# A change to a kernel

A Trainium2 kernel in raw Bass. Each change is traced through the code before it is run; then its result is given, and at the end why.

## The inputs

From the reference program:

~~~python
D_MODEL = 1024
BATCH = 1
SEQ = 1024
DEPTH = 1
MEM_LEN = 256
N_MLSTM_HEADS = 4
MLSTM_HEAD_DIM = 128
MLSTM_WIDTH = N_MLSTM_HEADS * MLSTM_HEAD_DIM
CONV_WIDTH = 4
MLSTM_CHUNK = 128
N_DIFF_HEADS = 4
DIFF_QK_DIM = 64
DIFF_V_DIM = 2 * DIFF_QK_DIM
DIFF_WIDTH = N_DIFF_HEADS * DIFF_V_DIM
Q_BLOCK = 128
N_MEM_HEADS = 4
MEM_HEAD_DIM = 128
MEM_WIDTH = N_MEM_HEADS * MEM_HEAD_DIM
MIX_WIDTH = MLSTM_WIDTH + DIFF_WIDTH + MEM_WIDTH
IN_WIDTHS = (MLSTM_WIDTH, MLSTM_WIDTH, MLSTM_WIDTH,
             2 * N_DIFF_HEADS * DIFF_QK_DIM, 2 * N_DIFF_HEADS * DIFF_QK_DIM, DIFF_WIDTH, DIFF_WIDTH,
             MEM_WIDTH, MEM_WIDTH)
IN_WIDTH = 4608
NORM_EPS = 1e-6
_first_inputs = first_inputs
_narrow_inputs = first_inputs
CHUNK = 64
LEFT_CHUNKS = 8
BAND = (LEFT_CHUNKS + 1) * CHUNK
ATT_HEADS = 8
ATT_HEAD_DIM = 64
ATT_WIDTH = ATT_HEADS * ATT_HEAD_DIM
MAX_REL_DIST = 128
SGU_CHUNK = 128
SGU_GROUPS = 4
SGU_WIDTH = 512
SGU_GROUP_DIM = SGU_WIDTH // SGU_GROUPS
def setup_inputs(seed=0):
    out = dict(first_inputs(seed))
    for name, value in second_inputs(seed + 1).items():
        if name != "x":
            out[name + "_2"] = value
    for name, value in third_inputs(seed + 2).items():
        if name != "x":
            out[name + "_3"] = value
    return out
def setup_inputs(seed=0):
    import zlib
    import numpy as np
    out = dict(_drawn_inputs(seed))
    spreads = {}
    factors = {}
    for name, (base, spread) in spreads.items():
        noise = np.random.default_rng([zlib.crc32(name.encode()), seed]).standard_normal(out[name].shape)
        drawn = base * np.exp(spread * noise) if base else spread * noise
        out[name] = __import__('jax').numpy.asarray(drawn.astype(out[name].dtype))
    for name, factor in factors.items():
        out[name] = (out[name] * factor).astype(out[name].dtype)
    return out
~~~

## The kernel

This version passes the check below. Parts that the changes do not touch are left out, as marked.

~~~python
import math
from contextlib import ExitStack
import concourse.bass as bass
from concourse import mybir
from concourse.alu_op_type import AluOpType as ALU
F32 = mybir.dt.float32
F32R = mybir.dt.float32r
ACT = mybir.ActivationFunctionType
AX = mybir.AxisListType.X
P = 128
D = 1024
KB = D // P
T = 1024
NT = T // P
HALF = 512
BANK = 512
QUAD = 4 * BANK
TILES = 16
# ... lines 19 to 26 left out
SPAN = 640
FF2 = 22
FF3 = 32
META = 16
LW = T + META
# ... lines 32 to 35 left out
def plan(blocks):
    tiles, where = [], {}
    slot = quad = 0
# ... lines 39 to 88 left out
def param_columns():
    at = 0
    for name, n in (("norm_g", 8), ("conv_w", 16), ("conv_b", 4), ("mnorm_g", 4), ("skip_m", 4), ("dnorm_g", 4),
# ... lines 92 to 96 left out
                    ("w_if", 12 * 36), ("ident", 128), ("ones", 128), ("mask_ts", 128), ("mask_qk", 128), ("eps", 1)):
# ... lines 98 to 104 left out
    def step(self, ins):
        ins.then_inc(self.sem, 1)
        self.n += 1
        return self.n
# ... lines 109 to 117 left out
def build(nc, xT, memT, stream, params, wqkv, sgu, bias2, lru_w, metaT, outT, o_scr, h_scr, blocks=(1, 2, 3)):
    TL, WH = plan(blocks)
    NSLOT = len(TL) // TILES
    with ExitStack() as ctx:
        sems = {}
        LATER = {"cc_first": ("c_scores", 8), "cc_hi": ("c_exp", 8), "cc_inv_kept": ("c_nm", 8), "cc_lo": ("c_p", 8),
                 "cc_moved": ("c_pt", 8), "cc_rdiag": ("c_ptk", 8), "cc_root": ("c_o", 8), "cc_rroot": ("c_oc", 8),
                 "cc_diag": ("ht_ready", 8), "cc_spread": ("pre_done", 8), "cc_var": ("hn_done", 8), "h3_done": ("d_ot", 8),
# ... lines 126 to 132 stand in the diff
            if n > 0:
                eng.wait_ge(*L(name, n))
        def S(name):
            if name in LATER:
                name = LATER[name][0]
            if name not in sems:
                sems[name] = ctx.enter_context(nc.semaphore(name))
            return sems[name]
        base = -(-nc.sbuf_base // 32) * 32
        def at(name, offset, shape, dt=F32):
            return nc.alloc_sbuf_tensor_at(name, shape, dt, offset=base + offset)
        ps = ctx.enter_context(nc.psum_tensor("ps", [P, 8 * BANK], F32))
# ... lines 145 to 147 left out
        X = 49152
        XHI = at("xhi", X, [P, KB, T], F32R)
        XLO = at("xlo", X + 32768, [P, KB, T], F32R)
        C = X + 66560
        PAR = at("par", C, [P, NPARAM])
        A = C + 8512
# ... lines 154 to 159 left out
        def par(name, j=0, n=1, rows=slice(0, P)):
            return PAR[rows, PARAMS[name][0] + j:PARAMS[name][0] + j + n]
        NCOL = small("norm_columns", [P, KB])
        H = at("h1", A, [P, KB, T])
        IDENT, ONES = par("ident", 0, P), par("ones", 0, P)
        EPSC = par("eps")
# ... lines 166 to 168 left out
        def free(quad):
            return S(f"quad_free{quad % 2}")
# ... lines 171 to 174 left out
        norm_counts = dict(sq=0, add=0, sum=0, root=0, recip=0, diag=0, inv=0, x=0, hi=0, lo=0)
        def norm_set(name, src, n, gain, scr, before, nb=KB, hi=None, lo=None, out=None, bank=0):
            N = dict(bank=QUAD * ((before + 1) % 2) + BANK * bank, src=src, n=n, gain=gain, nb=nb, hi=hi, lo=lo, out=out, before=dict(norm_counts),
# ... lines 178 to 180 left out
            cut = nb if hi else 0
            for step, k in (("sq", nb), ("add", nb - 1), ("sum", 1), ("root", 1), ("recip", 1), ("diag", 1),
                            ("inv", 1), ("x", applied), ("hi", cut), ("lo", cut)):
                norm_counts[step] += k
            return N
        def of(N, step, n):
            return S("norm_" + step), N["before"][step] + n
        def norm_square(act, N, b):
            if b >= 2:
                act.wait_ge(*of(N, "add", b - 1))
            dst = N["acc"][:, :] if b == 0 else N["sq"][:, b % 2, :]
            nc.scalar.activation(dst, N["src"](b), ACT.Square).then_inc(S("norm_sq"), 1)
# ... lines 193 to 202 left out
        def norm_sum(pe, N):
            pe.wait_ge(*of(N, "add", N["nb"] - 1))
            for j, w in norm_tiles(N):
                mm = nc.tensor.matmul(ps[0:w, N["bank"] + j:N["bank"] + j + 1], N["acc"][:, P * j:P * j + w],
                                      par("ones", 0, 1), start=True, stop=True)
            mm.then_inc(S("norm_sum"), 1)
            pe.wait_ge(*of(N, "diag", 1))
            for c in range(0, N["n"], HALF):
                w, rows = min(HALF, N["n"] - c), min(P, N["n"])
                mm = nc.tensor.matmul(ps[:, N["bank"] + c:N["bank"] + c + w], ONES[0:rows, :], N["diag"][0:rows, c:c + w],
                                      start=True, stop=True)
            mm.then_inc(S("norm_inv"), 1)
        def norm_root(act, N):
            act.wait_ge(*of(N, "sum", 1))
            tiles, rows = len(norm_tiles(N)), min(P, N["n"])
            nc.scalar.activation(NCOL[0:rows, 0:tiles], ps[0:rows, N["bank"]:N["bank"] + tiles], ACT.Sqrt, bias=EPSC[0:rows, :],
                                 scale=1.0 / (N["nb"] * P)).then_inc(S("norm_root"), 1)
        def norm_inv(dve, N):
            tiles, rows = len(norm_tiles(N)), min(P, N["n"])
            dve.wait_ge(*of(N, "root", 1))
            nc.vector.reciprocal(NCOL[0:rows, 0:tiles], NCOL[0:rows, 0:tiles]).then_inc(S("norm_recip"), 1)
# ... lines 224 to 230 left out
        def norm_apply(dve, N, following=None):
            inv = norm_inv(dve, N)
            for b in range(N["nb"] + 1):
                if b < N["nb"]:
                    dst = N["out"](b) if N["out"] else N["sq"][:, b % 2, :]
                    if not N["out"] and b >= 2:
                        dve.wait_ge(*of(N, "lo", b - 1))
# ... lines 238 to 241 left out
                if b >= 1 and not N["out"]:
                    dve.wait_ge(*of(N, "hi", b))
                    nc.vector.tensor_tensor(N["lo"](b - 1), N["sq"][:, (b - 1) % 2, :], N["hi"](b - 1).bitcast(F32),
                                            ALU.subtract).then_inc(S("norm_lo"), 1)
        def norm_hi(act, N):
            for b in range(N["nb"]):
                act.wait_ge(*of(N, "x", b + 1))
                nc.scalar.activation(N["hi"](b), N["sq"][:, b % 2, :], ACT.Copy).then_inc(S("norm_hi"), 1)
        def slot_start(pe, slot, loop):
            pe.wait_ge(split_done, up(slot + 1, loop))
# ... lines 252 to 255 left out
        def feature_tiles(pe, where, outs, ks, xhi, xlo, chunks=((0, HALF, 0), (HALF, HALF, BANK)), ready=None,
                          qloop=None, sloop=None, o_per_quad=2, before=None):
            slot, quad = where
            t = 0
            for o in range(outs):
# ... lines 261 to 263 left out
                c0 = QUAD * (q % 2) + 2 * BANK * (o % o_per_quad)
                for n, k in enumerate(ks):
# ... lines 266 to 268 left out
                    first = t % TILES == 0
# ... lines 270 to 274 left out
                    for m, (w, x) in enumerate(((w_hi, xhi), (w_hi, xlo), (w_lo, xhi))):
                        for a, width, c in chunks:
# ... lines 277 to 280 left out
                            first = False
# ... lines 282 to 284 left out
        def down_tiles(pe, where, n, ready, sloop, qloop):
            slot, quad = where
            order = [(o, k) for o in range(4) for k in range(n - 1)] + [(o, n - 1) for o in range(4)]
            order += [(o, k) for o in range(4, 8) for k in range(n)]
            for o, k in order:
# ... lines 290 to 292 left out
                c0 = QUAD * (q % 2) + 2 * BANK * (o % 2)
                t = o * n + k
                s, r = slot + t // TILES, (slot + t // TILES) % 2
                first = t % TILES == 0
# ... lines 297 to 301 left out
                for m, (w, x) in enumerate(((w_hi, hhi), (w_hi, hlo), (w_lo, hhi))):
                    for a, c in ((0, 0), (HALF, BANK)):
# ... lines 304 to 307 left out
                        first = False
                if k == n - 1 and o % 2 == 1:
                    mm.then_inc(quad_ready, 1)
        def token_tiles(pe, where, xhi, xlo, nt=NT):
            slot, quad = where
            for i in range(2):
# ... lines 314 to 316 left out
                first = s > 0
                for tt in range(nt):
# ... lines 319 to 322 left out
                    for kk in range(4):
# ... lines 324 to 326 left out
                        for m, (x, w) in enumerate(((xhi, w_hi), (xhi, w_lo), (xlo, w_hi))):
# ... lines 328 to 331 left out
                            first = False
# ... lines 333 to 375 left out
        if 1 in blocks:
            XS = at("x_in", A, [P, KB, T])
            NRM1 = norm_set("n1", lambda b: XS[:, b, :], T, lambda b: par("norm_g", b), A + 32768, WH["x_m"][1],
                            hi=lambda b: XHI[:, b, :], lo=lambda b: XLO[:, b, :])
            PR = at("pre", A, [P, 12, T])
            XCV = PR[:, 0:4, :]
            QT = at("q_t", A + 16384, [P, H1, T])
            KT = at("k_t", A + 32768, [P, H1, T])
            OSTG = at("o_staged", A + 16384, [P, NT, HALF])
# ... lines 385 to 407 left out
            GD = small("g_d", [P, 4])
            SM = small("soft", [P, 4, 8])
# ... lines 410 to 423 left out
            MXH = at("mem_hi", A + 57344, [P, KB, MEM], F32R)
            MXL = at("mem_lo", A + 65536, [P, KB, MEM], F32R)
            MS = at("mem_in", A + 73728, [P, KB, MEM])
            NRMM = norm_set("nm", lambda b: MS[:, b, :], MEM, lambda b: par("mem_norm_g", b), A + 81920, WH["mem_k"][1],
                            hi=lambda b: MXH[:, b, :], lo=lambda b: MXL[:, b, :])
# ... lines 429 to 455 left out
        def pe_block1(pe):
# ... lines 457 to 463 left out
            for n in range(13):
# ... lines 465 to 484 left out
                if n == 3:
                    for tt in range(NT):
                        wait(pe, S("vt_kept"), tt - 1)
# ... lines 488 to 491 left out
                        mm.then_inc(S("vt_ready"), 1)
# ... lines 493 to 500 left out
            for c in range(NT + 1):
                if c >= 1:
                    pe.wait_ge(S("pt_done"), c)
# ... lines 504 to 512 left out
                if c < NT:
# ... lines 514 to 520 left out
                    mm.then_inc(S("bc_ready"), 1)
# ... lines 522 to 529 left out
            slot, quad = WH["q_d"]
# ... lines 531 to 625 left out
        def act_block1(act):
# ... lines 627 to 642 left out
            for s in range(2):
                q = q0 + s
                act.wait_ge(quad_ready, q + 1)
                for ob in range(2):
                    dst = OSTG[:, 4 * s + 2 * ob:4 * s + 2 * ob + 2, :].rearrange("p t c -> p (t c)")
# ... lines 648 to 652 left out
            for n in range(12):
# ... lines 654 to 660 left out
                dst = KT[:, n % 2, :] if n < 4 else (QT if n < 8 else KT)[:, n % 4, :]
# ... lines 662 to 711 left out
            for i in range(n_steps + 3):
                if i < n_steps:
                    n = P * (STEPS[i][1] + 1)
                    for m, buf in enumerate((P0[i % 2], P1[i % 2])):
                        act.wait_ge(S("d_nm"), 2 * i + m + 1)
                        nc.scalar.activation(buf[:, 0:n], ps[:, 2 * BANK * m:2 * BANK * m + n], ACT.Exp,
                                             bias=SM[:, i % 4, 2 + m:3 + m], scale=-1.0,
# ... lines 719 to 734 left out
            for g in range(2 * H1):
                act.wait_ge(S("d_ot"), g + 1)
                c = BANK * (6 + g % 2)
                nc.scalar.activation(PR[:, 4 + g // 2, HALF * (g % 2):HALF * (g % 2 + 1)], ps[:, c:c + BANK], ACT.Copy,
                                     scale=GD[:, g // 2:g // 2 + 1]).then_inc(S("d_od"), 1)
# ... lines 740 to 1019 left out
        def act_group(act, k, n, up_quad, blocks_before, loop):
            ql, bl = loop and (loop[0], loop[2]), loop and (loop[0], n)
            for j in range(n):
# ... lines 1023 to 1027 left out
                nc.scalar.activation(HH[:, j, :], FT[:, j % 2, :], ACT.Copy).then_inc(S(k + "_hi"), 1)
# ... lines 1029 to 1057 left out
        def pe_groups(pe, k, ready):
            at_group, full, rest, slots, quads = layer(k)
# ... lines 1060 to 1064 left out
        def act_groups(act, k):
            at_group, full, rest, slots, quads = layer(k)
# ... lines 1067 to 1071 left out
        def dve_groups(dve, k, stream_tile, N):
            at_group, full, rest, slots, quads = layer(k)
# ... lines 1074 to 1079 left out
        if 2 in blocks:
            NRM2 = norm_set("n2", lambda b: H[:, b, :], T, lambda b: par("norm_mix_2", b), A + 32768, WH["q_2"][1],
                            hi=lambda b: XHI[:, b, :], lo=lambda b: XLO[:, b, :])
# ... lines 1083 to 1097 left out
            SGW = at("sgu_w", A + 81920, [P, 1024])
# ... lines 1099 to 1106 left out
            NRMG = norm_set("n2g", lambda b: H2[:, b, :], T, lambda b: par("norm_ffn_2", b), A + 32768, WH["up_2_0"][1],
                            hi=lambda b: XHI[:, b, :], lo=lambda b: XLO[:, b, :])
# ... lines 1109 to 1192 left out
        def act_block2(act):
# ... lines 1194 to 1207 left out
            nc.scalar.activation(BIAS[:, :, :], BIAS[:, :, :], ACT.Copy, scale=-1.0).then_inc(S("bias_turned"), 1)
            act.wait_ge(S("h_spilled"), 16)
            for name, dst, scale in (("q_2", Q2, -(64.0 ** -0.5)), ("k_2", K2, 1.0)):
                q0 = WH[name][1]
                for b in range(4):
                    q = q0 + b // 2
                    act.wait_ge(quad_ready, q + 1)
                    nc.scalar.activation(dst[:, b, :], half(q, b % 2), ACT.Copy, scale=scale).then_inc(free(q), 1)
            q0 = WH["v_2"][1]
            for s in range(2):
                act.wait_ge(quad_ready, q0 + s + 1)
                for ob in range(2):
                    nc.scalar.activation(V2[:, 4 * s + 2 * ob:4 * s + 2 * ob + 2, :],
                                         half(q0 + s, ob).rearrange("p (t c) -> p t c", t=2), ACT.Copy).then_inc(free(q0 + s), 1)
            n_steps = len(STEPS2)
            for i in range(n_steps + 2):
                if i >= 2:
# ... lines 1225 to 1228 left out
                    nc.scalar.activation(PT2[:, s % 3, 0:n], ps[:, 4 * BANK:4 * BANK + n], ACT.Copy).then_inc(S("a_ptk"), 1)
# ... lines 1230 to 1236 left out
            for b in range(4):
                nc.scalar.activation(ATH[:, b, :], AT[:, b, :], ACT.Copy).then_inc(S("att_hi_done"), 1)
            def gates(branch, pair):
                q0 = WH[f"gate_{branch}{pair}"][1]
                for b in range(4):
                    q = q0 + b // 2
                    act.wait_ge(quad_ready, q + 1)
                    if pair:
                        before = WH[f"branch_{branch}0"][1] + b // 2
                        act.wait_ge(free(before), freed(before, b % 2))
                    nc.scalar.activation(SG[:, b, :], half(q, b % 2), ACT.Sigmoid,
                                         bias=par("b_gate_2", 8 * branch + 4 * pair + b)).then_inc(free(q), 1)
# ... lines 1249 to 1263 left out
            nc.scalar.activation(MV2[:, :, 1], MV2[:, :, 1], ACT.Sqrt, bias=EPSC).then_inc(S("vs_sd"), 1)
# ... lines 1265 to 1269 left out
            for g in range(4):
# ... lines 1271 to 1273 left out
                nc.scalar.activation(SH[:, g, :], U2[:, g, :], ACT.Copy).then_inc(S("sgu_hi_done"), 1)
# ... lines 1275 to 1279 left out
            for b in range(KB):
                act.wait_ge(S("merged"), b + 1)
                nc.scalar.activation(XHI[:, b, :], MG[:, b, :], ACT.Copy).then_inc(S("mg_hi"), 1)
# ... lines 1283 to 1288 left out
            act.wait_ge(*of(NRMG, "lo", KB))
# ... lines 1290 to 1296 left out
        def dve_block2(dve):
# ... lines 1298 to 1356 left out
            v.step(nc.vector.reciprocal(MV2[:, :, 1], MV2[:, :, 1]))
            v.wait()
            for tt in range(NT):
# ... lines 1360 to 1362 left out
                nc.vector.tensor_tensor(x, x, SGN[:, 0:HALF], ALU.mult).then_inc(S("vn"), 1)
                dve.wait_ge(S("vn"), 3 * tt + 2)
                nc.vector.tensor_tensor(x, x, SGN[:, HALF:2 * HALF], ALU.add).then_inc(S("vn"), 1)
            uq = WH["u_2"][1]
            for g in range(4):
# ... lines 1368 to 1371 left out
                bias = SGW[:, HALF + P * g:HALF + P * (g + 1)].unsqueeze(1).to_broadcast([P, NT, P])
                nc.vector.tensor_tensor(TS[:, g % 2, :].rearrange("p (t c) -> p t c", t=NT), mixed, bias, ALU.add)\
# ... lines 1374 to 1394 left out
            dve.wait_ge(*of(NRMG, "lo", KB))
            dve_groups(dve, "f2", H2, NRMO)
            norm_apply(dve, NRMO)
        if 3 in blocks:
            H2I = H2 if 2 in blocks else at("h2", A, [P, KB, T])
            MT = at("meta", A + 49152, [P, KB, META])
            XH3 = at("xhi3", X, [P, KB, LW], F32R)
# ... lines 1402 to 1410 stand in the diff
            CCO = at("c_out", A + 17152, [P, 4, T])
            SGC = at("c_gate", A + 50240, [P, 2, LW])
            XL_ = at("x_lru", A + 33536, [P, 4, 3 + LW])
            YLW = at("y_lru", A + 33536, [P, 4, LW])
            GL = at("g_lru", A + 50240, [P, 4, T])
            TX = at("l_x", A + 66624, [P, LW])
            TI = at("l_i", A + 70784, [P, LW])
            TU = at("l_u", A + 74944, [P, LW])
            TR = at("l_r", A + 79104, [P, LW])
            LRUW = at("lru_w", A + 83264, [P, 2, 4, P])
            NC4 = small("lru_rate", [P, 2, 4])
            NCT = small("lru_rate_tmp", [P, 4])
            SQ3 = at("squares_3", A, [P, 2, T])
            DIAG3 = at("diag_3", A + 8192, [P, T])
# ... lines 1425 to 1430 stand in the diff
            RCOL = small("cc_root_columns", [P, NT])
            H3 = at("h3", A, [P, KB, T])
            NRMP = norm_set("n3p", lambda b: H3[:, b, :], T, lambda b: par("norm_mlp_g_3", b), A + 54336, WH["up_3_0"][1],
                            hi=lambda b: XHI[:, b, :], lo=lambda b: XLO[:, b, :])
            NRME = norm_set("n3o", lambda b: H3[:, b, :], T, lambda b: par("norm_final_g_3", b), A + 32768, 0,
# ... lines 1436 to 1438 left out
            QUAD3 = {("l" if k == "g" and i >= 12 else k, b): FIRST3 + i for i, (k, b) in enumerate(TRIOS)}
            MINE, OTHER = QUAD * (WH["out_3b"][1] % 2), QUAD * ((WH["out_3b"][1] + 1) % 2)
            PIECES = [(g, a, w) for a, w in ((0, HALF), (HALF, HALF), (T, META)) for g in range(2)]
        def trio(q, a=0, w=T):
            c = 3 * BANK * (q % 2)
            return ps[:, c + a:c + a + w]
        def piece_cols(a, w):
            s = 0 if a == T else a + META
            return slice(s, s + w)
        def pe_out(pe, name, o, ready=None):
            slot, quad = WH[name]
            r, q = slot % 2, quad + o
            if q >= 2:
                pe.wait_ge(free(q), 2 * (q // 2))
# ... lines 1453 to 1468 stand in the diff
            pe.wait_ge(S("l_conv"), 3 * (b + 1))
            for i, (g, a, w) in enumerate(PIECES):
                n = len(PIECES) * b + i
                wait(pe, S("l_gate"), n - 1)
                c = BANK * (6 + n % 2)
                nc.tensor.matmul(ps[:, c:c + w], LRUW[:, g, b, :], TX[:, piece_cols(a, w)], start=True, stop=True)\
                    .then_inc(S("l_piece"), 1)
        def pe_block3(pe):
            norm_sum(pe, NRM3M)
            norm_sum(pe, NRM3)
            pe.wait_ge(*of(NRM3M, "lo", KB))
            pe_out(pe, "vg_0", 0, lambda n: of(NRM3, "lo", n + 1))
# ... lines 1481 to 1495 left out
            pe_out(pe, "g_0", 0)
            pe_gates(pe, 3)
            pe_out(pe, "g_0", 1)
            pe_out(pe, "g_2", 0)
            pe_out(pe, "g_2", 1)
            last = QUAD3["l", 3]
# ... lines 1502 to 1534 stand in the diff
                    if first:
                        slot_start(pe, s, None)
                    if o == 0:
                        pe.wait_ge(*L("l_lo", k + 1))
                    w_hi, w_lo = WHI[:, r, t % TILES, :], WLO[:, r, t % TILES, :]
                    for m, (w, x) in enumerate(((w_hi, xhi), (w_hi, xlo), (w_lo, xhi))):
                        for a in (0, HALF):
                            mm = nc.tensor.matmul(ps[:, c0 + a:c0 + a + HALF], w, x(k, a, HALF),
                                                  start=(k == 0 and m == 0), stop=False)
                            if first:
                                mm.then_inc(slot_used, 1)
                            first = False
                pe.wait_ge(*L(f"h3_loaded{o // 4}", 16))
                for a in (0, HALF):
# ... lines 1549 to 1573 stand in the diff
        def act_block3(act):
            if 2 not in blocks:
                for b in range(KB):
                    act.dma_start(H2I[:, b, :], xT[P * b:P * (b + 1), :]).then_inc(S("h2_in"), 16)
                act.wait_ge(S("h2_in"), 16 * KB)
# ... lines 1579 to 1596 left out
            act.wait_ge(S("rate_a"), 1)
            nc.scalar.activation(NCT[:, :], NCT[:, :], ACT.Exp, scale=-1.0).then_inc(S("rate_a"), 1)
            act.wait_ge(S("rate_a"), 2)
            nc.scalar.activation(NCT[:, :], NCT[:, :], ACT.Ln, bias=1.0).then_inc(S("rate_a"), 1)
            act.wait_ge(S("h2_spilled"), 16)
# ... lines 1602 to 1609 stand in the diff
                keep("v", b, CC[:, b, :], PADC, ACT.Copy)
            def keep_g(b):
                wait(act, S("c_gated"), b - 1)
                keep("g", b, SGC[:, b % 2, :], 0, ACT.Sigmoid)
            def keep_l(b):
# ... lines 1615 to 1617 left out
                nc.scalar.activation(GL[:, b, :], trio(q), ACT.Gelu_apprx_tanh).then_inc(free(q), 2)
            def long_first(b):
                act.wait_ge(S("c_gated"), b + 1)
                nc.scalar.activation(CCO[:, b, :], CC[:, b, META:META + T], ACT.Identity, bias=par("cc_conv_b_3", b),
                                     scale=par("cc_conv_w_3", b)).then_inc(S("cc_first"), 1)
            def short_first(b):
                wait(act, S("l_t"), b)
                act.wait_ge(free(QUAD3["x", b]), 2 * (QUAD3["x", b] // 2) + 2)
                act.wait_ge(*L("pads_set", 2))
                nc.scalar.activation(TX[:, :], XL_[:, b, 0:LW], ACT.Identity, bias=par("lru_conv_b_3", b),
                                     scale=par("lru_conv_w_3", b)).then_inc(S("l_first"), 1)
            def rates(b):
                wait(act, S("l_scan"), b)
                for i, (g, a, w) in enumerate(PIECES):
# ... lines 1632 to 1634 left out
                    dst, bias = (TU, par("lru_gate_a_b_3", b)) if g == 0 else (TI, par("lru_gate_x_b_3", b))
                    nc.scalar.activation(dst[:, piece_cols(a, w)], ps[:, c:c + w], ACT.Sigmoid, bias=bias).then_inc(S("l_gate"), 1)
                act.wait_ge(S("l_gate"), len(PIECES) * (b + 1))
                nc.scalar.activation(TR[:, :], TU[:, :], ACT.Exp, scale=NC4[:, 1, b:b + 1]).then_inc(S("l_a"), 1)
                act.wait_ge(S("l_a"), b + 1)
                nc.scalar.activation(TU[:, :], TU[:, :], ACT.Tanh, scale=NC4[:, 0, b:b + 1]).then_inc(S("l_u"), 1)
# ... lines 1641 to 1643 left out
            def rate_root(b):
                act.wait_ge(S("l_t"), b + 1)
                nc.scalar.activation(TU[:, :], TU[:, :], ACT.Sqrt).then_inc(S("l_m"), 1)
            def square(s, x):
                wait_later(act, "m_sum", s - 1)
                nc.scalar.activation(SQ3[:, s % 2, :], x, ACT.Square).then_inc(S("m_sq"), 1)
# ... lines 1650 to 1686 left out
            h_blocks = h_scr.rearrange("(b p) t -> p b t", p=P)
            act.wait_ge(S("l_scan"), 4)
            act.dma_start(HL3[0][:, :, :], h_blocks[:, 0:4, :]).then_inc(S("h3_loaded0"), 16)
            act.wait_ge(S("cc_conv"), 3 * (CCK - 1))
            for b in range(4):
# ... lines 1692 to 1699 stand in the diff
                act.wait_ge(*L("l_scaled", b + 1))
                nc.scalar.activation(XHI[:, b, :], YLW[:, b, META:LW], ACT.Copy).then_inc(S("l_hi"), 1)
            act.wait_ge(*L("l_lo", 4))
            act.dma_start(HL3[1][:, :, :], h_blocks[:, 4:8, :]).then_inc(S("h3_loaded1"), 16)
            def keep_half(o):
# ... lines 1705 to 1717 stand in the diff
                                     scale=par("cc_ln_g_3", b)).then_inc(S("cc_silu"), 1)
# ... lines 1719 to 1730 stand in the diff
            for b in range(KB):
                act.wait_ge(*L("h3_done", b + 1))
                norm_square(act, NRMP, b)
            norm_root(act, NRMP)
            norm_hi(act, NRMP)
            act.wait_ge(*of(NRMP, "lo", KB))
            act_groups(act, "f3")
            q0 = WH[f"down_3_{FF3 // 4 - 1}"][1]
# ... lines 1739 to 1743 left out
        def dve_block3(dve):
# ... lines 1745 to 1753 left out
            dve.wait_ge(*of(NRM3, "lo", KB))
            nc.vector.memset(CC[:, :, 0:PADC], 0.0).then_inc(S("pads_set"), 1)
            nc.vector.memset(XL_[:, :, 0:3], 0.0).then_inc(S("pads_set"), 1)
            dve.wait_ge(*L("pads_set", 2))
# ... lines 1758 to 1768 left out
            def short_convolution(b):
                for k in range(1, 4):
                    if k == 1:
                        dve.wait_ge(*L("l_first", b + 1))
                    else:
                        dve.wait_ge(S("l_conv"), 3 * b + k - 1)
                    nc.vector.scalar_tensor_tensor(TX[:, :], XL_[:, b, k:k + LW], par("lru_conv_w_3", 4 * k + b), TX[:, :],
# ... lines 1776 to 1790 left out
            def gate_input(b):
                kept("v", b)
                kept("g", b)
                c = CC[:, b, PADC:PADC + LW]
                nc.vector.tensor_tensor(c, c, SGC[:, b % 2, :], ALU.mult).then_inc(S("c_gated"), 1)
            def taps(b, first, end):
                for k in range(first, end):
                    if k == 1:
                        dve.wait_ge(*L("cc_first", b + 1))
                    else:
                        dve.wait_ge(S("cc_conv"), (CCK - 1) * b + k - 1)
                    nc.vector.scalar_tensor_tensor(CCO[:, b, :], CC[:, b, META + k:META + k + T], par("cc_conv_w_3", 4 * k + b),
                                                   CCO[:, b, :], ALU.mult, ALU.add).then_inc(S("cc_conv"), 1)
            def spread_column(dst, column):
                return nc.vector.tensor_tensor(dst[:, :].rearrange("p (j t) -> p j t", j=NT),
                                               IDENT.unsqueeze(1).to_broadcast([P, NT, P]),
# ... lines 1807 to 1842 left out
            recurrence(3, 2)
            taps(3, 1, 10)
            dve.wait_ge(S("l_scan"), 4)
            for b in range(4):
                kept("l", b)
# ... lines 1848 to 1855 stand in the diff
            dve.wait_ge(*L("l_inv", 1))
            for b in range(5):
                if b < 4:
                    y = YLW[:, b, META:LW]
                    nc.vector.scalar_tensor_tensor(y, y, par("out_norm_lru_g_3", b), ps[:, OTHER:OTHER + T], ALU.mult, ALU.mult)\
                        .then_inc(S("l_scaled"), 1)
                if b >= 1:
                    dve.wait_ge(*L("l_hi", b))
# ... lines 1864 to 1871 stand in the diff
            dve.wait_ge(*L("cc_var", 2))
            nc.vector.scalar_tensor_tensor(VCOL[:, :], s2, 1.0 / (4 * P), VCOL[:, :], ALU.mult, ALU.subtract).then_inc(S("cc_var"), 1)
            dve.wait_ge(*L("cc_var", 3))
            nc.vector.tensor_scalar(VCOL[:, :], VCOL[:, :], 0.0, None, ALU.max).then_inc(S("cc_var"), 1)
            dve.wait_ge(*L("cc_root", 1))
            v.step(nc.vector.reciprocal(RCOL[:, :], RCOL[:, :]))
            v.wait()
            spread_column(DIAG3, RCOL).then_inc(S("cc_diag"), 1)
            v.step(nc.vector.scalar_tensor_tensor(MCOL[:, :], MCOL[:, :], -1.0, RCOL[:, :], ALU.mult, ALU.mult))
            v.wait()
            spread_column(DIAG3M, MCOL).then_inc(S("cc_diag"), 1)
            dve.wait_ge(*L("cc_spread", 2))
            def cc_low(b):
                dve.wait_ge(*L("cc_hi", b + 1))
                nc.vector.scalar_tensor_tensor(XLO[:, 4 + b, :], CCO[:, b, :], par("out_norm_cc_g_3", b),
                                               XHI[:, 4 + b, :].bitcast(F32), ALU.mult, ALU.subtract).then_inc(S("cc_lo"), 1)
            for b in range(4):
                nc.vector.tensor_tensor(CCO[:, b, :], CCO[:, b, :], ps[:, OTHER:OTHER + T], ALU.mult).then_inc(S("cc_moved"), 1)
                dve.wait_ge(*L("cc_moved", 2 * b + 1))
                nc.vector.tensor_tensor(CCO[:, b, :], CCO[:, b, :], ps[:, OTHER + 2 * BANK:OTHER + 2 * BANK + T], ALU.add)\
                    .then_inc(S("cc_moved"), 1)
# ... lines 1893 to 1900 stand in the diff
            dve.wait_ge(*L("cc_lo", 4))
            for b in range(KB):
                q = WH["out_3b"][1] + b // 2
                dve.wait_ge(quad_ready, q + 1)
                nc.vector.tensor_tensor(H3[:, b, :], half(q, b % 2), INVC[:, :], ALU.mult).then_inc(free(q), 1)
# ... lines 1906 to 1911 left out
            dve.wait_ge(*of(NRMP, "lo", KB))
# ... lines 1913 to 1943 left out
def kernel(**inputs):
# ... lines 1945 to 1949 left out
    tiles, _ = plan(BLOCKS)
    stream = np.empty((len(tiles) // TILES, P, TILES, P), np.float32)
    for n, (w, k, c) in enumerate(tiles):
# ... lines 1953 to 1955 left out
        at, n = PARAMS[name]
# ... lines 1957 to 1971 left out
    put("ones", 1.0)
# ... lines 1973 to 1976 left out
    row, col = np.arange(P)[:, None], np.arange(SPAN)[None, :]
    rel = np.clip(SPAN - P + row - col, -128, 128) + 128
# ... lines 1979 to 2001 left out
~~~

## The check

Each version is built for the chip and then run in the instruction-level simulator with its race detector on. The run must end, and the outputs must be finite and agree with the reference within bounds. A version can fail by a data race, a semaphore race, a deadlock, NaN or inf, wrong values, a read of memory that it has not written, or a refusal by the build. The simulator fills memory that was never written with NaN and refuses most reads of bytes that still belong to an earlier tile.

## Change 1, to the kernel above

~~~diff
--- before.py
+++ after.py
@@ -126,7 +126,8 @@
                  "h3_loaded0": ("x_again0", 16), "h3_loaded1": ("x_again1", 16), "l_diag": ("d_od", 8),
                  "l_first": ("conv_done", 16), "l_hi": ("silu_done", 4), "l_inv": ("skip_done", 4), "l_lo": ("qkv_ready", 12),
                  "l_root": ("c_done", 8), "l_scaled": ("e_done", 8), "lh_kept": ("num_ready", 8), "lh_ready": ("cu_ready", 8),
-                 "m_sq": ("bc_ready", 8), "m_sum": ("kt_ready", 8), "pads_set": ("sc_ready", 8)}
+                 "m_sq": ("bc_ready", 8), "m_sum": ("kt_ready", 8), "pads_set": ("sc_ready", 8), "l_cols": ("vt_ready", 8),
+                 "cc_rows": ("vt_kept", 8), "cc_cols": ("w_exp", 8), "r_cols": ("pt_done", 8)}
         def L(name, n):
             return S(name), LATER[name][1] + n
         def wait_later(eng, name, n):
@@ -1402,9 +1403,9 @@
             XL3 = at("xlo3", X + 33280, [P, KB, LW], F32R)
             FIRST3 = WH[PAIRS3[0][0]][1]
             NRM3M = norm_set("n3m", lambda b: MT[:, b, :], META, lambda b: par("norm_mix_g_3", b), A + 49664, FIRST3,
-                             hi=lambda b: XH3[:, b, T:LW], lo=lambda b: XL3[:, b, T:LW])
+                             hi=lambda b: XH3[:, b, 0:META], lo=lambda b: XL3[:, b, 0:META])
             NRM3 = norm_set("n3", lambda b: H2I[:, b, :], T, lambda b: par("norm_mix_g_3", b), A + 32768, FIRST3,
-                            hi=lambda b: XH3[:, b, 0:T], lo=lambda b: XL3[:, b, 0:T])
+                            hi=lambda b: XH3[:, b, META:LW], lo=lambda b: XL3[:, b, META:LW])
             x3hi, x3lo = (lambda k, a, w: XH3[:, k, a:a + w]), (lambda k, a, w: XL3[:, k, a:a + w])
             PADC = CCK - 1
             CC = at("c_in", A, [P, 4, PADC + LW])
@@ -1425,6 +1426,8 @@
             DIAG3M = at("diag_mean_3", A + 12288, [P, T])
             HL3 = [at("h3_low", A + 66624, [P, 4, T]), at("h3_high", A + 33536, [P, 4, T])]
             INVC = at("cc_inverse", A + 50240, [P, T])
+            ROWS3 = at("rows_3", A + 83264, [64, T])
+            THIRDS = ((0, 348), (348, 346), (694, 346))
             LCOL = small("lru_columns", [P, NT])
             MCOL = small("cc_mean_columns", [P, NT])
             VCOL = small("cc_var_columns", [P, NT])
@@ -1453,16 +1456,16 @@
             c0 = 3 * BANK * (q % 2)
             if o == 0:
                 slot_start(pe, slot, None)
-            chunks = ((0, HALF), (HALF, HALF)) if name in ("g_0", "g_2") else ((0, HALF), (HALF, HALF), (T, META))
+            chunks = ((META, HALF), (META + HALF, HALF)) if name in ("g_0", "g_2") else THIRDS
             for k in range(KB):
                 if ready:
                     pe.wait_ge(*ready(k))
                 w_hi, w_lo = WHI[:, r, KB * o + k, :], WLO[:, r, KB * o + k, :]
                 for m, (w, x) in enumerate(((w_hi, x3hi), (w_hi, x3lo), (w_lo, x3hi))):
-                    for a, width in chunks:
-                        mm = nc.tensor.matmul(ps[:, c0 + a:c0 + a + width], w, x(k, a, width),
+                    for i, (a, width) in enumerate(chunks):
+                        mm = nc.tensor.matmul(ps[:, c0 + BANK * i:c0 + BANK * i + width], w, x(k, a, width),
                                               start=(k == 0 and m == 0), stop=(k == KB - 1 and m == 2))
-                        if o == k == m == a == 0 and slot > 0:
+                        if o == k == m == i == 0 and slot > 0:
                             mm.then_inc(slot_used, 1)
             mm.then_inc(quad_ready, 1)
         def pe_gates(pe, b):
@@ -1502,33 +1505,41 @@
             for q in (last - 1, last):
                 pe.wait_ge(free(q), 2 * (q // 2) + 2)
             pe.wait_ge(S("l_gate"), 4 * len(PIECES))
-            def column_sums(x, c, first, end):
-                for j in range(NT):
-                    mm = nc.tensor.matmul(ps[:, c + j:c + j + 1], x[:, P * j:P * (j + 1)], par("ones", 0, 1),
-                                          start=first and j == 0, stop=end and j == NT - 1)
-                return mm
-            def squares(s, c, first):
+            def row_sums(s, c, b, *more):
                 pe.wait_ge(*L("m_sq", s + 1))
-                column_sums(SQ3[:, s % 2, :], c, first, s % 4 == 3).then_inc(S("m_sum"), 1)
+                for a in range(0, T, HALF):
+                    for row, x in ((0, SQ3[:, s % 2, :]),) + more:
+                        mm = nc.tensor.matmul(ps[row:row + 1, c + a:c + a + HALF], par("ones", 0, 1), x[:, a:a + HALF],
+                                              start=(b == 0), stop=(b == 3))
+                mm.then_inc(S("m_sum"), 1)
             def cc_sums(b):
                 pe.wait_ge(S("cc_conv"), (CCK - 1) * (b + 1))
-                column_sums(CCO[:, b, :], OTHER + 2 * BANK, b == 0, False)
-                squares(4 + b, OTHER + 2 * BANK + NT, False)
+                row_sums(4 + b, OTHER + 2 * BANK, b, (32, CCO[:, b, :]))
+            def columns(row, c):
+                for j in range(NT):
+                    mm = nc.tensor.transpose(ps[:, c + j:c + j + 1], ROWS3[row:row + 1, P * j:P * (j + 1)],
+                                             IDENT[row:row + 1, row:row + 1])
+                return mm
             def spread(diag, c):
                 for a in range(0, T, HALF):
                     mm = nc.tensor.matmul(ps[:, c + a:c + a + HALF], ONES, diag[:, a:a + HALF], start=True, stop=True)
                 return mm
             for b in range(4):
-                squares(b, OTHER + 3 * BANK, b == 0)
+                row_sums(b, OTHER, b)
+            cc_sums(0)
+            cc_sums(1)
+            pe.wait_ge(*L("l_root", 1))
+            columns(0, OTHER).then_inc(S("l_cols"), 1)
+            cc_sums(2)
             pe.wait_ge(*L("l_diag", 1))
             spread(DIAG3, OTHER).then_inc(S("l_inv"), 1)
-            for b in range(3):
-                cc_sums(b)
             slot = WH["out_3a"][0]
-            def lru_half(o):
+            def lru_half(o, between=None):
                 c0 = MINE + 2 * BANK * (o % 2)
                 wait_later(pe, "lh_kept", o - 1)
                 for k in range(4):
+                    if between and k == between[0]:
+                        between[1]()
                     t = 4 * o + k
                     s, r = slot + t // TILES, (slot + t // TILES) % 2
                     first = t % TILES == 0
@@ -1549,25 +1560,34 @@
                     mm = nc.tensor.matmul(ps[:, c0 + a:c0 + a + HALF], IDENT, HL3[o // 4][:, o % 4, a:a + HALF],
                                           start=False, stop=True)
                 mm.then_inc(S("lh_ready"), 1)
-            for o in range(5):
+            def cc_columns():
+                pe.wait_ge(*L("cc_rows", 2))
+                columns(32, OTHER)
+                columns(0, OTHER + NT).then_inc(S("cc_cols"), 1)
+            def cc_spreads():
+                pe.wait_ge(*L("cc_diag", 2))
+                spread(DIAG3, OTHER).then_inc(S("cc_spread"), 1)
+                spread(DIAG3M, OTHER + 2 * BANK).then_inc(S("cc_spread"), 1)
+            for o in range(3):
                 lru_half(o)
             cc_sums(3)
-            lru_half(5)
-            pe.wait_ge(*L("cc_diag", 2))
-            spread(DIAG3, OTHER).then_inc(S("cc_spread"), 1)
-            spread(DIAG3M, OTHER + 2 * BANK).then_inc(S("cc_spread"), 1)
-            lru_half(6)
-            lru_half(7)
+            lru_half(3, (2, cc_columns))
+            lru_half(4, (1, cc_spreads))
+            for o in range(5, 8):
+                lru_half(o)
             pe.wait_ge(*L("lh_kept", 8))
             def rms_sums():
                 pe.wait_ge(*L("cc_moved", 8))
                 for b in range(4):
-                    squares(8 + b, OTHER + 2 * BANK, b == 0)
+                    row_sums(8 + b, OTHER + 2 * BANK, b)
+            def rms_columns():
+                pe.wait_ge(*L("cc_rroot", 1))
+                columns(0, OTHER).then_inc(S("r_cols"), 1)
             def rms_spread():
                 pe.wait_ge(*L("cc_rdiag", 1))
                 spread(DIAG3, OTHER).then_inc(S("cc_inv"), 1)
             feature_tiles(pe, WH["out_3b"], 8, range(4, 8), xhi, xlo, ready=lambda n: L("cc_lo", n + 1),
-                          before={(1, 0): rms_sums, (1, 3): rms_spread, (2, 0): lambda: pe.wait_ge(*L("cc_inv_kept", 1))})
+                          before={(1, 0): rms_sums, (1, 2): rms_columns, (1, 4): rms_spread, (2, 0): lambda: pe.wait_ge(*L("cc_inv_kept", 1))})
             norm_sum(pe, NRMP)
             pe_groups(pe, "f3", lambda n: of(NRMP, "lo", n + 1))
             norm_sum(pe, NRME)
@@ -1602,8 +1622,11 @@
             def keep(kind, b, dst, pad, func):
                 q = QUAD3[kind, b]
                 act.wait_ge(quad_ready, q + 1)
-                nc.scalar.activation(dst[:, pad + META:pad + LW], trio(q), func).then_inc(free(q), 1)
-                nc.scalar.activation(dst[:, pad:pad + META], trio(q, T, META), func).then_inc(free(q), 1)
+                c, w, rest = 3 * BANK * (q % 2), THIRDS[0][1], THIRDS[1][1]
+                nc.scalar.activation(dst[:, pad:pad + w], ps[:, c:c + w], func).then_inc(free(q), 1)
+                nc.scalar.activation(dst[:, pad + w:pad + LW].rearrange("p (i t) -> p i t", i=2),
+                                     ps[:, c + BANK:c + 3 * BANK].rearrange("p (i t) -> p i t", i=2)[:, :, 0:rest], func)\
+                    .then_inc(free(q), 1)
             def keep_x(b):
                 keep("x", b, XL_[:, b, :], 3, ACT.Copy)
             def keep_v(b):
@@ -1692,8 +1715,8 @@
                 act.wait_ge(S("y_lru_done"), b + 1)
                 square(b, YLW[:, b, META:LW])
             act.wait_ge(*L("m_sum", 4))
-            nc.scalar.activation(LCOL[:, :], ps[:, OTHER + 3 * BANK:OTHER + 3 * BANK + NT], ACT.Sqrt, bias=EPSC,
-                                 scale=1.0 / (4 * P)).then_inc(S("l_root"), 1)
+            nc.scalar.activation(ROWS3[0:1, :], ps[0:1, OTHER:OTHER + T], ACT.Sqrt, bias=EPSC[0:1, :], scale=1.0 / (4 * P))\
+                .then_inc(S("l_root"), 1)
             for b in range(3):
                 square(4 + b, CCO[:, b, :])
             for b in range(4):
@@ -1705,13 +1728,19 @@
                 act.wait_ge(*L("lh_ready", o + 1))
                 c0 = MINE + 2 * BANK * (o % 2)
                 nc.scalar.activation(HL3[o // 4][:, o % 4, :], ps[:, c0:c0 + T], ACT.Copy).then_inc(S("lh_kept"), 1)
-            for o in range(5):
+            for o in range(2):
                 keep_half(o)
             act.wait_ge(S("cc_conv"), 4 * (CCK - 1))
             square(7, CCO[:, 3, :])
+            keep_half(2)
+            act.wait_ge(*L("m_sum", 8))
+            for row in (32, 0):
+                nc.scalar.activation(ROWS3[row:row + 1, :], ps[row:row + 1, OTHER + 2 * BANK:OTHER + 2 * BANK + T], ACT.Copy)\
+                    .then_inc(S("cc_rows"), 1)
             act.wait_ge(*L("cc_var", 4))
             nc.scalar.activation(RCOL[:, :], VCOL[:, :], ACT.Sqrt, bias=EPSC).then_inc(S("cc_root"), 1)
-            keep_half(5)
+            keep_half(3)
+            keep_half(4)
             for b in range(4):
                 act.wait_ge(*L("cc_moved", 2 * (b + 1)))
                 nc.scalar.activation(CCO[:, b, :], CCO[:, b, :], ACT.Silu, bias=par("cc_ln_b_3", b),
@@ -1719,12 +1748,12 @@
                 act.wait_ge(S("cc_silu"), b + 1)
                 nc.scalar.activation(XHI[:, 4 + b, :], CCO[:, b, :], ACT.Copy, scale=par("out_norm_cc_g_3", b))\
                     .then_inc(S("cc_hi"), 1)
-                if b < 2:
-                    keep_half(6 + b)
+                if b < 3:
+                    keep_half(5 + b)
             for b in range(4):
                 square(8 + b, CCO[:, b, :])
             act.wait_ge(*L("m_sum", 12))
-            nc.scalar.activation(RCOL[:, :], ps[:, OTHER + 2 * BANK:OTHER + 2 * BANK + NT], ACT.Sqrt, bias=EPSC,
+            nc.scalar.activation(ROWS3[0:1, :], ps[0:1, OTHER + 2 * BANK:OTHER + 2 * BANK + T], ACT.Sqrt, bias=EPSC[0:1, :],
                                  scale=1.0 / (4 * P)).then_inc(S("cc_rroot"), 1)
             act.wait_ge(S("cc_inv"), 1)
             nc.scalar.activation(INVC[:, :], ps[:, OTHER:OTHER + T], ACT.Copy).then_inc(S("cc_inv_kept"), 1)
@@ -1848,8 +1877,8 @@
                 y = YLW[:, b, META:LW]
                 nc.vector.tensor_tensor(y, y, GL[:, b, :], ALU.mult).then_inc(S("y_lru_done"), 1)
             taps(3, 10, 18)
-            dve.wait_ge(*L("l_root", 1))
-            v.step(nc.vector.reciprocal(LCOL[:, :], LCOL[:, :]))
+            dve.wait_ge(*L("l_cols", 1))
+            v.step(nc.vector.reciprocal(LCOL[:, :], ps[:, OTHER:OTHER + NT]))
             v.wait()
             spread_column(DIAG3, LCOL).then_inc(S("l_diag"), 1)
             taps(3, 18, 22)
@@ -1864,8 +1893,8 @@
                     nc.vector.tensor_tensor(XLO[:, b - 1, :], YLW[:, b - 1, META:LW], XHI[:, b - 1, :].bitcast(F32), ALU.subtract)\
                         .then_inc(S("l_lo"), 1)
             taps(3, 22, CCK)
-            s1, s2 = (ps[:, OTHER + 2 * BANK + NT * n:OTHER + 2 * BANK + NT * (n + 1)] for n in range(2))
-            dve.wait_ge(*L("m_sum", 8))
+            s1, s2 = (ps[:, OTHER + NT * n:OTHER + NT * (n + 1)] for n in range(2))
+            dve.wait_ge(*L("cc_cols", 1))
             nc.vector.tensor_scalar(MCOL[:, :], s1, 1.0 / (4 * P), None, ALU.mult).then_inc(S("cc_var"), 1)
             dve.wait_ge(*L("cc_var", 1))
             nc.vector.tensor_tensor(VCOL[:, :], MCOL[:, :], MCOL[:, :], ALU.mult).then_inc(S("cc_var"), 1)
@@ -1893,8 +1922,8 @@
                 if b >= 1:
                     cc_low(b - 1)
             cc_low(3)
-            dve.wait_ge(*L("cc_rroot", 1))
-            v.step(nc.vector.reciprocal(RCOL[:, :], RCOL[:, :]))
+            dve.wait_ge(*L("r_cols", 1))
+            v.step(nc.vector.reciprocal(RCOL[:, :], ps[:, OTHER:OTHER + NT]))
             v.wait()
             spread_column(DIAG3, RCOL).then_inc(S("cc_rdiag"), 1)
             dve.wait_ge(*L("cc_inv_kept", 1))
~~~

### Trace

1. The hunks in order.
 - LATER gains `l_cols`→`vt_ready`, `cc_rows`→`vt_kept`, `cc_cols`→`w_exp` and `r_cols`→`pt_done`, each at base 8.
 - NRM3M and NRM3 write XH3/XL3 with meta first (0:16), then the tokens (16:1040).
 - New ROWS3 at A+83264, [64, T]; new THIRDS.
 - `pe_out` uses one bank per chunk.
 - The column sums become row sums in PSUM rows 0 and 32, plus `columns` transposes.
 - The LRU and cc schedule moves on PE: `cc_columns`, `cc_spreads`, `rms_columns`. The `before` dictionary of `out_3b` changes.
 - `keep` reads three banks.
 - ACT writes ROWS3 rows instead of column roots, and the `keep_half` order moves.
 - DVE reads reciprocals and s1, s2 from OTHER columns.

2. Aliases. `vt_ready` gets one increment per tt in range(8), so 8. `pt_done` is waited up to 8. The final totals of `vt_kept` and `w_exp` stand in left-out lines. The printed lines contradict none of the bases.

3. Does the layout shift stay consistent? THIRDS covers 0..348, 348..694 and 694..1040, which is exactly LW. The banks are c0, c0+512 and c0+1024, and each width is under 512. `keep` puts 348 columns at `pad`, then 2×346 = 692 at pad+348, ending at pad+1040. The destination was meta first already, and XH3 is now too. "g_0" and "g_2" start at META with two halves into banks 0 and 1, which `trio(q)` reads as 1024 contiguous columns. `free(q)` still gets two increments per keep. The layout agrees.

4. Does ROWS3 collide? LRUW occupies the same 4096 bytes. PE passes `pe.wait_ge(S("l_gate"), 4 * len(PIECES))` before the row sums, and ACT writes ROWS3 only after `m_sum` 4, so the gate matmuls have ended. Only rows 0 and 32 are ever read. Row 0 is written under `l_root` and row 32 under `cc_rows`, each before its transpose waits. No unwritten byte is read.

5. Row sums. Each matmul has stationary ones [128, 1], a moving operand of 512 columns and an output of one partition. Row 0 and row 32 are in different quadrants, so `start=(b == 0)` of one does not clear the other's bits, by the Trainium skill's PSUM page. LRU sums use OTHER banks 0 and 1; cc sums use banks 2 and 3. ACT's read into `ROWS3[0:1, :]` follows `m_sum` 4.

6. Does the early part of PE hang? ACT issues squares 0..3, waits `m_sum` 4, does `l_root`, then squares 4..6, where square(6) waits `m_sum` 5. PE's `cc_sums(0)` needs `m_sq` 5 and supplies `m_sum` 5; `cc_sums(1)` needs 6; `columns(0, OTHER)` needs `l_root`, already given; `cc_sums(2)` needs 7. DVE takes `l_cols`, forms LCOL and DIAG3, and PE's spread waits `l_diag`. This advances.

7. The LRU halves. PE runs halves 0, 1, 2; half 2 waits `lh_kept` 1. Then `cc_sums(3)` needs `m_sq` 8. ACT has kept 0 and 1 and does square(7) with `m_sum` 6 passed, then keep_half(2), then `m_sum` 8 and the two row copies. Half 3 stops at k = 2 for `cc_rows` 2, which needs nothing from half 3. DVE's `cc_var` chain then lets ACT give `cc_root`, and keep_half(3) follows. Half 4 stops at k = 1 for `cc_diag` 2, which DVE gives after `cc_root`. Half 4 itself needed `lh_kept` 3, from keep_half(2). No cycle here.

8. Is OTHER bank 0 free when `cc_columns` writes it? DVE reads the LRU spread there for `l_scaled`. PE passed `l_lo` 4 in half 0, and that follows all four `l_scaled`. s1 is row 32, the plain sum; s2 is row 0, the squares. They match the column order.

9. The two calls in `cc_columns` use contraction rows 32 and 0. `columns(32, OTHER)` and `columns(0, OTHER + NT)` write adjacent columns of one bank, back to back, from different row tiles. The Trainium skill's PSUM page says different row tiles may not write one bank at once and that software must keep them apart; nothing stands between the eighth transpose and the ninth. The byte ranges are disjoint and both run on one in-order queue, so whether the check's detector reports it is uncertain. It stays open as a possible bank conflict.

10. The `before` table. The old entries were (1, 0), (1, 3), (2, 0); the new are `(1, 0): rms_sums, (1, 2): rms_columns, (1, 4): rms_spread` and (2, 0). What can the second number be? The lookup itself is left out, but the loop is `for n, k in enumerate(ks)` and the call passes `range(4, 8)`, so n is 0, 1, 2, 3 and k is 4, 5, 6, 7. The old keys 0 and 3 must both have fired in the passing version, since `cc_inv` and `m_sum` 12 were waited for. Key 0 excludes k, and no code is left out between the m loop and the chunk loop, so the index is not finer than n.

11. Is the first number perhaps a quad, with eight tiles in it? Then (1, 3) of the passing kernel would spread into OTHER while output 2 accumulates at OTHER, since `c0 = QUAD * (q % 2) + ...` puts the second quad there. That would destroy output 2. Keyed by o, (2, 0) is exactly the first write into OTHER, and its wait on `cc_inv_kept` makes sense. So the key is (o, n).

12. Run by hand: o = 1 calls `rms_sums` at n = 0 and `rms_columns` at n = 2, then ends at n = 3. (1, 4) is never met, so `rms_spread` never runs. It holds the only `cc_inv` increment printed. `rms_columns` does complete: ACT writes ROWS3 after `m_sum` 12 and gives `cc_rroot`, DVE then forms DIAG3 and gives `cc_rdiag`.

13. What follows: ACT stands at `act.wait_ge(S("cc_inv"), 1)`, so `cc_inv_kept` is never given. PE at (2, 0) waits `cc_inv_kept` 1, and DVE stands at `dve.wait_ge(*L("cc_inv_kept", 1))`. All three engines stop.

14. Remaining: EPSC[0:1] and the one-partition ACT operands start at partition 0 or 32 and are legal; a VectorE reciprocal takes one PSUM input, also legal.

15. Weighing: the missed key hangs every schedule, inferred from the enumerate bounds with the lookup unseen. The row-tile conflict of step 9 comes earlier in time but is only possible, and its detection is unsure. The forecast is a hang at `cc_inv`, with a PSUM conflict as the second candidate.

Verdict before the run: it deadlocks (chance of passing: 7 in 100).

### Result

The version failed with a data race.

~~~text
PsumBankConflict: PSUM bank conflict (core 0): PE WRITE(ps) and the earlier PE WRITE(ps) both use PSUM bank 0, partitions 0-31, and nothing orders them: the earlier instruction is PE instruction #10993 and engine PE is only synchronized with PE instructions through #10973. PSUM collision: two Tensor Engine matmuls from different row tiles (stationary operands at SBUF partitions 32 and 0, tiling mode 32x128) write the same PSUM bank quadrant (partitions 0-127 and 0-127) without ordering. The PE array runs different row tiles of one tiling mode concurrently; on trn2 this is NRT error 1004 (PSUM_COLLISION) at 4 or more fp32 columns per matmul and silently wrong sums at 1-2 columns.
Prior Instruction I-10464 :  PE Matmult out=[dt.float32@ps_set+7:[[4096, 128], [1, 1]]] in=[dt.float32@par_54_set+48953:[[1498, 1], [1, 1]], dt.float32@rows_3_320_set+33664:[[1024, 1], [1, 128]]] start_tensor_calc=True stop_tensor_calc=True is_transpose=True tile_size=(32, 128) tile_position=(32, 0) 
Current Instruction I-10465 :  PE Matmult out=[dt.float32@ps_set+8:[[4096, 128], [1, 1]]] in=[dt.float32@par_54_set+985:[[1498, 1], [1, 1]], dt.float32@rows_3_320_set:[[1024, 1], [1, 128]]] start_tensor_calc=True stop_tensor_calc=True is_transpose=True tile_size=(32, 128) tile_position=(0, 0) 
~~~

## Trying a fix

Step 9 found it: I-10464 (partition 32, ps+7) and I-10465 (partition 0, ps+8) are the eighth and ninth transposes, both in bank 0. The second group needs another bank; bank 1 is idle and needs no wait. Step 12's key (1, 4) must become (1, 3).

~~~diff
--- before.py
+++ after.py
@@ -1564,5 +1564,5 @@
                 pe.wait_ge(*L("cc_rows", 2))
                 columns(32, OTHER)
-                columns(0, OTHER + NT).then_inc(S("cc_cols"), 1)
+                columns(0, OTHER + BANK).then_inc(S("cc_cols"), 1)
             def cc_spreads():
                 pe.wait_ge(*L("cc_diag", 2))
@@ -1588,5 +1588,5 @@
                 spread(DIAG3, OTHER).then_inc(S("cc_inv"), 1)
             feature_tiles(pe, WH["out_3b"], 8, range(4, 8), xhi, xlo, ready=lambda n: L("cc_lo", n + 1),
-                          before={(1, 0): rms_sums, (1, 2): rms_columns, (1, 4): rms_spread, (2, 0): lambda: pe.wait_ge(*L("cc_inv_kept", 1))})
+                          before={(1, 0): rms_sums, (1, 2): rms_columns, (1, 3): rms_spread, (2, 0): lambda: pe.wait_ge(*L("cc_inv_kept", 1))})
             norm_sum(pe, NRMP)
             pe_groups(pe, "f3", lambda n: of(NRMP, "lo", n + 1))
@@ -1894,5 +1894,5 @@
                         .then_inc(S("l_lo"), 1)
             taps(3, 22, CCK)
-            s1, s2 = (ps[:, OTHER + NT * n:OTHER + NT * (n + 1)] for n in range(2))
+            s1, s2 = (ps[:, OTHER + BANK * n:OTHER + BANK * n + NT] for n in range(2))
             dve.wait_ge(*L("cc_cols", 1))
             nc.vector.tensor_scalar(MCOL[:, :], s1, 1.0 / (4 * P), None, ALU.mult).then_inc(S("cc_var"), 1)
~~~

The two row tiles now write banks 0 and 1, and s2 reads where its columns land. Bank 1's old LRU spread was fully read before l_lo 4, and the next writes there follow cc_diag 2. Key (1, 3) fired in the passing version, so cc_inv should be given. The remaining risk is a semaphore base resting on left-out lines, or a later fault that the conflict hid; both seem small. Chance of passing: 85 in 100.

The patched version passed the check.

The run confirms the pair of edits that moves the squares' columns to `OTHER + BANK`; nothing ran on a chip. They cure the conflict with no added wait and give up no part of the change, only one shared bank. The key `(1, 3)` rests on a left-out lookup and was not run alone, so "must become" is unproven: the run shows that it works, not that `(1, 4)` hangs.

## Why change 1 failed

The rule that decides the case is on the Trainium skill's PSUM page: different row tiles may not write one bank at the same time, and software must keep them apart. Disjoint columns do not help. Before the change the column sums contracted all 128 partitions, so they had no two row tiles.

A chip could give wrong values here: the message gives silently wrong sums at 1-2 columns, and each transpose writes one column. No chip run is shown.

The trace in hindsight. Step 9 found the pair exactly, then left it "possible" because "both run on one in-order queue" and the detector's answer was "uncertain". Queue order does not keep row tiles of one tiling mode apart: the array runs them concurrently. The check fails a version for a data race, and the result files this conflict as one.

Step 15 then ranked it below the hang. The two calls are adjacent on every schedule and precede `out_3b`, so the conflict came first.

The hang of steps 12 and 13 was never reached. The old key `(1, 3)` stands in a removed line of the diff, but the lookup is left out. The patched version passed with `(1, 3)`, which fits the reading that n ends at 3; no run tested `(1, 4)` without the conflict, so the hang stays likely and not shown.

To carry over. When adjacent transposes or matmuls take short stationary operands from different start partitions, compare the banks and quadrants of their outputs: disjoint columns and one TensorE queue do not make the writes safe.
